# A change to a kernel

A Trainium2 kernel in raw Bass. Each change is traced through the code before it is run; then its result is given, and at the end why.

## The inputs

From the reference program:

~~~python
D_MODEL = 1024
BATCH = 1
SEQ = 512
DEPTH = 1
GRID_W = 64
CTX_LEN = 256
MIX_WIDTH = D_MODEL
RWKV_WIDTH = MIX_WIDTH // 2
HEAD_SIZE = 64
RWKV_HEADS = RWKV_WIDTH // HEAD_SIZE
FNET_WIDTH = MIX_WIDTH - RWKV_WIDTH
FNET_GROUPS = 8
FNET_GROUP_W = FNET_WIDTH // FNET_GROUPS
DECAY_LORA = 64
ICLR_LORA = 64
GATE_LORA = 128
N_DIR = 2
SHIFT_WIDTH = 3 * RWKV_WIDTH + N_DIR * (DECAY_LORA + ICLR_LORA + GATE_LORA)
IN_WIDTH = SHIFT_WIDTH + FNET_WIDTH
N_EXPERTS = 32
TOP_K = 4
D_FF = D_MODEL
SWIGLU_LIMIT = 7.0
SWIGLU_ALPHA = 1.702
EXPERT_BLOCK = 128
DEEPNORM_ALPHA = (2.0 * DEPTH) ** 0.25
DEEPNORM_BETA = (8.0 * DEPTH) ** -0.25
LN_EPS = 1e-5
GN_EPS = 64e-5
DEPTH_2 = 2
HEAD_DIM = 64
Q_BLOCK = 128
ROPE_THETA = 10000.0
EPS = 1e-6
NSA_HEADS = 8
NSA_KV_GROUPS = 2
NSA_CMP_LEN = 32
NSA_CMP_STRIDE = 16
NSA_CMP_HIDDEN = 128
NSA_SEL_LEN = 64
NSA_SEL_TOPK = 16
NSA_WINDOW = 512
FORCE_SCORE = 1e9
NSA_WIDTH = NSA_HEADS * HEAD_DIM
NSA_KV_WIDTH = NSA_KV_GROUPS * HEAD_DIM
def setup_inputs(seed=0):
    out = dict(first_inputs(seed))
    for name, value in second_inputs(seed + 1).items():
        if name != "x":
            out[name + "_2"] = value
    return out
def setup_inputs(seed=0):
    import zlib
    import numpy as np
    out = dict(_drawn_inputs(seed))
    spreads = {}
    factors = {'c_ctx': 2.88,
     'b_ada': 3.591,
     'w2_decay': 8.0,
     'a0': 3.39,
     'a2_iclr': 3.948,
     'r_k': 7.457,
     'k_k': 5.135,
     'k_a': 5.708,
     'gn_g': 8.0,
     'gn_b': 8.0,
     'b_fno': 8.0,
     'b_router': 8.0,
     'b1': 8.0,
     'b2': 8.0,
     'norm_g_2': 3.075,
     'mem_norm_g_2': 8.0,
     'nsa_q_norm_2': 8.0,
     'nsa_k_norm_2': 8.0,
     'cmp_pe_k_2': 8.0,
     'cmp_pe_v_2': 4.24,
     'fox_q_norm_2': 8.0,
     'fox_k_norm_2': 8.0,
     'mem_q_norm_2': 8.0,
     'mem_k_norm_2': 8.0}
    for name, (base, spread) in spreads.items():
        noise = np.random.default_rng([zlib.crc32(name.encode()), seed]).standard_normal(out[name].shape)
        drawn = base * np.exp(spread * noise) if base else spread * noise
        out[name] = __import__('jax').numpy.asarray(drawn.astype(out[name].dtype))
    for name, factor in factors.items():
        out[name] = (out[name] * factor).astype(out[name].dtype)
    return out
~~~

## The kernel

This version passes the check below. Parts that the changes do not touch are left out, as marked.

~~~python
from contextlib import ExitStack, contextmanager
import numpy as np
import concourse.bass as bass
from concourse import mybir
F32 = mybir.dt.float32
F32R = mybir.dt.float32r
I32 = mybir.dt.int32
U32 = mybir.dt.uint32
ALU = mybir.AluOpType
ACT = mybir.ActivationFunctionType
AX_X = mybir.AxisListType.X
P = 128
# ... lines 13 to 16 left out
TT = SEQ // P
ALLT = SEQ + CTX
TA = ALLT // P
# ... lines 20 to 22 left out
HS = 64
# ... lines 24 to 44 left out
NCMP = 31
# ... lines 46 to 50 left out
def constants():
# ... lines 52 to 85 left out
    ok = (n[None, :] < NCMP) & (n[None, :] * 16 + 31 <= t[:, None])
    def rows(a):
# ... lines 88 to 90 left out
    half = 32
# ... lines 92 to 141 left out
def bc(ap, axis, n):
    ap = ap.unsqueeze(axis)
    shape = list(ap.shape)
    shape[axis] = n
    return ap.to_broadcast(shape)
# ... lines 147 to 174 left out
def front(nc, A, ps, T, Q, ring, first_weights, H, spill):
    S = T["s"]
    nq = 4
    ada_names = [f"ada_in{i}" for i in range(len(ring))]
    with stage(nc, *ada_names, "lat_in", "ctx_in", "tab_in", "col_in", "ln_in", "c_in", "w_first", "sig_ready", "wide_ready", "prod", "part_out",
# ... lines 180 to 189 left out
        groups = [(t, h) for t in range(TA) for h in range(2)]
# ... lines 191 to 211 left out
        def _(act):
# ... lines 213 to 222 left out
            for v, ts in enumerate((slice(0, TT), slice(TT, TA))):
                act.wait_ge(var_ready, v + 1)
                act.activation(mv[:, ts, 1], mv[:, ts, 1], ACT.Sqrt).then_inc(root_ready, 1)
# ... lines 226 to 230 left out
            def part_kept(n):
                act.wait_ge(prod, n + 1)
                if n >= 2:
                    act.wait_ge(cols, n - 1)
# ... lines 235 to 243 left out
            act.wait_ge(turned_out, len(groups))
# ... lines 245 to 257 left out
        def _(dve):
# ... lines 259 to 268 left out
            def rows_scaled(v):
# ... lines 270 to 272 left out
                for t in parts[v]:
                    dve.tensor_scalar(x[:, t, :], x[:, t, :], mv[:, t, 0:1], mv[:, t, 1:2], ALU.subtract, ALU.mult).then_inc(scaled, 1)
# ... lines 275 to 279 left out
            dve.tensor_reduce(Q["sel"][:, :], S("ident").rearrange("p (j q) -> p q j", q=32)[:, 0:2, :], AX_X, ALU.add).then_inc(sel_ready, 1)
# ... lines 281 to 288 left out
            dve.wait_ge(cols, nq)
# ... lines 290 to 295 left out
            dve.wait_ge(turned_out, len(groups))
            for i, (v, k) in enumerate(jobs):
# ... lines 298 to 300 left out
                dve.tensor_tensor(result(v, k, "lo"), h, result(v, k, "hi").bitcast(F32), ALU.subtract).then_inc(lo_done, 1)
# ... lines 302 to 305 left out
        def _(pe):
# ... lines 307 to 321 left out
            def columns(n):
# ... lines 323 to 326 left out
                last.then_inc(cols, 1)
# ... lines 328 to 356 left out
def project_in(nc, A, bank, T, H, ring, whi, wlo, F, rows_out, cleared):
# ... lines 358 to 360 left out
    with stage(nc, *names, "mu_in", "mu_ready", "lat", "ctx", "padded", "kept", "dve_step", "padded_used", "shift_done", "squashed", "w_hi", "w_lo",
# ... lines 362 to 445 left out
        def _(dve):
# ... lines 447 to 449 left out
            def lower_weights(j):
                dve.wait_ge(w_hi, j + 1)
                dve.tensor_tensor(wlo[j // 2 % nb][:, :, (j % 2) * P:(j % 2) * P + P], piece(j), whi[j % 2].bitcast(F32), ALU.subtract).then_inc(w_lo, 1)
# ... lines 453 to 481 left out
def load_head(sp, A, rows, weights, l, c, memt, landed):
    sp.dma_start(rows[:, :, :], memt[l]).then_inc(landed, 16)
# ... lines 484 to 494 left out
def rwkv_prepare(nc, A, ps, T, W, c, memt, kvrows, kv1_in):
    S = T["s"]
# ... lines 497 to 500 left out
    with stage(nc, "low", "sig", "sq_in", "sumsq", "capped", "root", "inverse", "spread", "exp_in", "exps", "rk_ready", "rk_sum",
# ... lines 502 to 504 left out
        groups = [(lambda t: v[:, t * P:(t + 1) * P], W["vrow"][:, ts, :], ts) for ts in parts]
# ... lines 506 to 520 left out
        def _(pe):
# ... lines 522 to 527 left out
            def turn_rows(g):
                src, _, ts = groups[g]
# ... lines 530 to 572 left out
        def _(act):
            def rows_out(g):
                _, dst, ts = groups[g]
                act.wait_ge(turned, g + 1)
                act.activation(dst, ps[:, T_BANKS[g % 4], 0:(ts.stop - ts.start) * P].rearrange("p (a b) -> p a b", b=P), ACT.Copy).then_inc(turned_out, 1)
# ... lines 578 to 590 left out
            for d in range(2):
# ... lines 592 to 594 left out
                act.activation(W["lw"][:, d, :], W["ci"][:, d, :], ACT.Exp, scale=-DECAY).then_inc(act_step, 1)
                act.wait_ge(act_step, d + 1)
                act.activation(W["ci"][:, d, :], W["ci"][:, d, :], ACT.Exp, scale=DECAY).then_inc(exps, 1)
# ... lines 598 to 605 left out
            act.wait_ge(turned_out, len(groups))
        @block.vector
        def _(dve):
            done = Chain(dve, dve_step)
            done(dve.tensor_scalar(W["kk"][:, :], k, par[:, 6:7], None, ALU.mult))
            for d in range(2):
# ... lines 612 to 616 left out
                if d == 0:
                    dve.tensor_tensor(W["e1"][:, d, :], ci, lw, ALU.subtract).then_inc(exp_in, 1)
# ... lines 619 to 626 left out
            dve.reciprocal(W["inv"][:, :], W["inv"][:, :]).then_inc(inverse, 1)
# ... lines 628 to 648 left out
def rwkv_chunks(nc, ps, T, W):
    S = T["s"]
# ... lines 651 to 672 left out
    with stage(nc, "eyes", "scores", "masked", "near", "started", "y_prod", "y_out", "x_prod", "x_out", "t_prod", "t_out", "akv", "akv_out",
# ... lines 674 to 683 left out
        def _(pe):
            def tokens(tt, c2):
                return slice(tt * P + CH * c2, tt * P + CH * c2 + CH)
            def score(g):
                for d in range(2):
# ... lines 689 to 696 left out
                    mm.then_inc(scores, 1)
            def score_context(g):
# ... lines 699 to 707 left out
                mm.then_inc(scores, 1)
# ... lines 709 to 857 left out
        def _(dve):
            done = Chain(dve, dve_step)
            def begin(g):
                if g < LAT:
                    for d in range(2):
                        dve.wait_ge(scores, 2 * g + d + 1)
# ... lines 864 to 868 left out
                else:
                    dve.wait_ge(scores, 2 * LAT + 1)
# ... lines 871 to 916 left out
def load_modulation(sp, A, W, c, ada_in):
    w = A["w_ada"][0].rearrange("(k p) n -> p k n", p=P)
    for q in range(2):
        at = (4 + 2 * c + q) * 512
        for half in range(2):
            sp.dma_start(W["ada"][2 * q + half], w[:, 4 * half:4 * half + 4, at:at + 512]).then_inc(ada_in, 16)
    at = (4 + 2 * c) * 512
    sp.dma_start(W["adab"][:, :], A["b_ada"][:, at:at + 1024]).then_inc(ada_in, 16)
def rwkv_scan(nc, A, ps, T, W, c, memt, kv0_in, ada_in):
# ... lines 926 to 929 left out
    with stage(nc, "zeroed", "moved0", "moved1", "state0", "state1", "seen", "added", "based") as (
# ... lines 931 to 937 left out
        def _(pool):
# ... lines 939 to 944 left out
            rows = W["base"][:, :].rearrange("p (g s) -> p g s", s=P)
            pool.tensor_tensor(rows, rows, bc(T["gnb"][:, c * P:(c + 1) * P], 1, 8), ALU.add).then_inc(based, 1)
# ... lines 947 to 983 left out
    S = T["s"]
# ... lines 985 to 1058 left out
def fourier(nc, A, ps, T, B, Y, memt):
    F = T["b"]
    halves = SEQ // 2
    with stage(nc, "folded", "folded_out", "chan", "chan_out", "pos", "pos_out", "mem_in", "mg_in", "mt", "mt_out", "mean_in", "root", "memt_kept",
# ... lines 1063 to 1098 left out
        def _(pe):
# ... lines 1100 to 1103 left out
            for i in range(2 * TT):
# ... lines 1105 to 1109 left out
                for j in range(4):
                    rows = T["fT"][:, j, :].rearrange("p (h q r) -> p r h q", h=2, r=2)[:, tt // 2, tt % 2, :]
# ... lines 1112 to 1147 left out
def mix_out(nc, A, ps, T, spill, H, K, N, kvrows, mods, mods_kept):
    S = T["s"]
    with stage(nc, "w_in0", "w_in1", "w_in2", "w_in3", "x_in", "gate_in", "mod_in", "row_hi", "row_lo", "hi_done", "lo_done", "prod", "dve_step", "pool_step",
# ... lines 1151 to 1156 left out
        def _(sp):
# ... lines 1158 to 1168 left out
            sp.dma_start(N["shift"][:, :], mods[0, D:2 * D].partition_broadcast(P)).then_inc(mod_in, 16)
# ... lines 1170 to 1174 left out
            done(pool.tensor_tensor(N["both"][:, :], N["bias"][:, :], N["scale"][:, :], ALU.mult))
            done(pool.tensor_tensor(N["shift"][:, :], N["shift"][:, :], N["both"][:, :], ALU.add))
# ... lines 1177 to 1203 left out
        def _(dve):
            done = Chain(dve, dve_step)
            for j in range(4):
                at = slice(2 * j, 2 * j + 2)
                dve.wait_ge(row_hi, j + 1)
                dve.tensor_tensor(H["lo"][:, at, :], T["mixT"][:, at, :], H["hi"][:, at, :].bitcast(F32), ALU.subtract).then_inc(row_lo, 1)
            for q in range(4):
                dve.wait_ge(hi_done, q + 1)
                dve.tensor_tensor(K["lo"][q][:, :, :], K["raw"][q][:, :, :], K["hi"][q][:, :, :].bitcast(F32), ALU.subtract).then_inc(lo_done, 1)
# ... lines 1213 to 1225 left out
            for n in range(2):
                cut = slice(n * 512, (n + 1) * 512)
# ... lines 1228 to 1232 left out
def settle(nc, A, ps, T, R, M, N, spill, rows_in, raw_in, stored, kmt):
    S = T["s"]
# ... lines 1235 to 1238 left out
    with stage(nc, "b_in", "var_ready", "root_ready", "scaled", "normed", "taken", "h_ready", "kept", "saved", "turned", "ht_out", "high", "pool_step",
# ... lines 1240 to 1258 left out
        def _(pool):
# ... lines 1260 to 1268 left out
            for i in (1, 3):
                lo = slice(E * i, E * i + E)
                done(pool.tensor_tensor(M["b12"][lo, :], N["b1r"][lo, :], M["b12"][lo, :].bitcast(F32), ALU.subtract))
        @block.tensor
        def _(pe):
            def turn_rows(t):
# ... lines 1275 to 1277 left out
                for k in range(KD):
                    mm = pe.transpose(ps[:, 2 * (t % 2) + k // 4, (k % 4) * P:(k % 4) * P + P], h[:, t, k * P:(k + 1) * P], S("ident"))
# ... lines 1280 to 1286 left out
            for i in range(2 * LAYERS):
                for j in range(2):
                    for m in range(2):
                        at = (2 * (i % 2) + j) * P
                        mm = pe.transpose(ps[:, 4 + i, (2 * j + m) * P:(2 * j + m + 1) * P], N["kvr"][:, 2 * (i // 2) + m, at:at + P], S("ident"))
# ... lines 1292 to 1313 left out
            for tt in range(TT):
                last = pe.transpose(ps[0:E, 6, tt * P:(tt + 1) * P], R["gates"][:, tt, :], S("ident"))
            last.then_inc(gt_turned, 1)
            pe.wait_ge(listed, 1)
            for j in range(JK):
                for lanes in (slice(0, 64), slice(64, P)):
# ... lines 1320 to 1322 left out
        def _(act):
# ... lines 1324 to 1344 left out
            act.activation(T["g4"][:, :, :], T["g4"][:, :, :], ACT.Exp).then_inc(e4, 1)
# ... lines 1346 to 1350 left out
        def _(dve):
# ... lines 1352 to 1356 left out
            done(dve.reciprocal(mv[:, :, 1], mv[:, :, 1]))
            dve.scalar_tensor_tensor(out=N["minus"][:, :], in0=mv[:, :, 0], scalar=-1.0, in1=mv[:, :, 1], op0=ALU.mult, op1=ALU.mult).then_inc(scaled, 1)
            for t in range(TT):
# ... lines 1360 to 1362 left out
                dve.tensor_tensor(h[:, t, :], h[:, t, :], N["shift"][:, :], ALU.add).then_inc(h_ready, 1)
# ... lines 1364 to 1368 left out
            dve.tensor_tensor(T["g4"][:, :, :], R["m8"][:, :, 0:TOPK], bc(R["m8"][:, :, 0], 2, TOPK), ALU.subtract).then_inc(top, 1)
# ... lines 1370 to 1380 left out
            dve.tensor_reduce(R["sel"][:, :, :], by_expert, AX_X, ALU.add).then_inc(sel, 1)
            dve.wait_ge(e4, 1)
            done(dve.tensor_reduce(R["sum4"][:, :], T["g4"][:, :, :], AX_X, ALU.add))
            done(dve.reciprocal(R["sum4"][:, :], R["sum4"][:, :]))
# ... lines 1385 to 1387 left out
            dve.tensor_reduce(R["gates"][:, :, :], part_by, AX_X, ALU.add).then_inc(gated, 1)
# ... lines 1389 to 1393 left out
            done(dve.tensor_reduce(R["nblk"][:, :], R["over"][:, :, :], AX_X, ALU.add))
# ... lines 1395 to 1399 left out
            done(dve.tensor_reduce(key, pairs, AX_X, ALU.add))
            done(dve.tensor_tensor(place, bc(S("turn"), 2, E), bc(key, 1, E), ALU.is_equal))
            done(dve.tensor_tensor(pairs, place, bc(R["nblk"][:, :], 1, E), ALU.mult))
            done(dve.tensor_reduce(R["nblk"][:, :], pairs, AX_X, ALU.add))
            done(dve.tensor_tensor_scan(key, S("ones")[:, 0:E], R["nblk"][:, :], 0.0, ALU.mult, ALU.add))
            done(dve.tensor_tensor(key, key, R["nblk"][:, :], ALU.subtract))
            done(dve.tensor_tensor(pairs, place.rearrange("p j e -> p e j"), bc(key, 1, E), ALU.mult))
            done(dve.tensor_reduce(R["first"][:, :], pairs, AX_X, ALU.add))
            def chosen(dst, per_token_expert):
                done(dve.tensor_tensor(part, eq, per_token_expert, ALU.mult))
                done(dve.tensor_reduce(dst, R["part"][:, :, :], AX_X, ALU.add))
# ... lines 1411 to 1415 left out
            done(dve.tensor_reduce(R["low"][:, :], R["over"][:, 0:JK, :], AX_X, ALU.add))
# ... lines 1417 to 1424 left out
            done(dve.tensor_reduce(key, pairs, AX_X, ALU.add))
# ... lines 1426 to 1434 left out
def experts(nc, A, ps, T, R, M, raw_in, stored, cleared, gathered, rows_in, rows_out):
    S = T["s"]
# ... lines 1437 to 1441 left out
    with stage(nc, "used", "indexed", "picked", "bias_done", "turned", "x_out", "biased", "mixed", "sig", "acted", "at", "at_out",
# ... lines 1443 to 1502 left out
        def _(pe):
# ... lines 1504 to 1508 left out
            def turn_rows(w):
                pe.wait_ge(gathered, w * 16 + 16)
                for k in range(KD // 2):
                    for half, rows in enumerate((slice(0, HT), slice(HT, P))):
                        o, x, eye = ps[:, TURNED + half, k * HT:(k + 1) * HT], M["xrow"][rows, k * P:(k + 1) * P], S("ident")[rows, rows]
                        mm = pe.transpose(o, x, eye) if k + half else pe.matmul(o, x, eye, start=True, stop=True)
# ... lines 1515 to 1520 left out
            def expert(i, j):
                e = i * EU + j
                with pe.Fori(0, blocks_of(pe, e)) as _:
                    w = now()
                    def piece(s):
                        slot, turn_no = (NP * j + s) % NS, (NP * j + s) // NS
                        pe.wait_ge(raw_in[slot], i * (16 * EU * NP // NS) + (16 * turn_no + 16))
                        for k in range(2):
                            kk = 2 * (s % 4) + k
                            for h in range(2):
                                part = slice(HT * h, HT * h + HT)
# ... lines 1532 to 1537 left out
                    def turn_act(p):
                        pe.wait_ge(acted, 2 * w + p + 1)
                        for i2 in range(2):
                            o, x = ps[:, ROWS_T, (2 * p + i2) * P:(2 * p + i2 + 1) * P], M["arow"][:, p, i2 * P:(i2 + 1) * P]
                            if p:
                                mm = pe.transpose(o, x, S("ident"))
                                continue
                            for part in (slice(0, HT), slice(HT, P)):
                                mm = pe.matmul(o[part, :], x[:, part], S("ident"), start=True, stop=True)
# ... lines 1547 to 1633 left out
def combine(nc, A, ps, T, x, G, spill, rows, rows_out, mods):
    S = T["s"]
    with stage(nc, "x_in", "par_in", "b2_in", "weighed", "summed", "var_ready", "root_ready", "dve_step") as (
# ... lines 1637 to 1645 left out
        def _(pool):
            for j in range(TT * TOPK):
                pool.indirect_dma_start(G["row"][:, j, :], None, rows_out, bass.IndirectOffsetOnAxis(ap=T["slot"][:, j:j + 1], axis=0)).then_inc(rows[j // TOPK], 16)
        @block.tensor
        def _(pe):
            pe.wait_ge(b2_in, 16)
            for tt in range(TT):
                for half in range(2):
                    pe.matmul(ps[:, 2 * tt + half, :], T["gT"][:, tt * P:(tt + 1) * P], G["b2"][:, half * 512:(half + 1) * 512],
                              start=True, stop=False)
            pe.wait_ge(weighed, TT * TOPK)
            for tt in range(TT):
                pe.wait_ge(rows[tt], 16 * TOPK)
                for half in range(2):
                    for k in range(TOPK):
                        mm = pe.matmul(ps[:, 2 * tt + half, :], G["weight"][:, TOPK * tt + k, :],
                                       G["row"][:, TOPK * tt + k, half * 512:(half + 1) * 512], start=False, stop=(k == TOPK - 1))
# ... lines 1663 to 1671 left out
        def _(dve):
# ... lines 1673 to 1685 left out
            def norm(t):
                dve.wait_ge(root_ready, t + 1)
                done(dve.reciprocal(mv[:, t, 1:2], mv[:, t, 1:2]))
                done(dve.tensor_scalar(x[:, t, :], x[:, t, :], mv[:, t, 0:1], mv[:, t, 1:2], ALU.subtract, ALU.mult))
                done(dve.tensor_tensor(x[:, t, :], x[:, t, :], G["gain"][:, :], ALU.mult))
                done(dve.tensor_tensor(x[:, t, :], x[:, t, :], G["bias"][:, :], ALU.add))
            for j in range(TT * TOPK):
                dve.tensor_scalar(G["weight"][:, j, :], S("ident"), T["g4"][:, j // TOPK, j % TOPK:j % TOPK + 1], None, ALU.mult).then_inc(weighed, 1)
# ... lines 1694 to 1698 left out
def project_z(nc, A, l, ps, T, L, x, X, ss, Z, silu, sg, sq, r, hi_t, lo_t, raw, hi, lo):
    S = T["s"]
# ... lines 1701 to 1716 left out
    with stage(nc, *[f"raw_in{i}" for i in range(nr)], "hi_done", "lo_done", "used", "prod", "prod_out", "sig", "silu_out", "mean_in", "root", "dve_step",
# ... lines 1718 to 1738 left out
        def _(pe):
            for t in range(TT):
                pe.wait_ge(h_ready, t + 1)
                for k in range(KD):
                    last = pe.transpose(ps[:, 2 * t + k // 4, (k % 4) * P:(k % 4) * P + P], X["h"][:, t, k * P:(k + 1) * P], S("ident"))
# ... lines 1744 to 1781 left out
        def _(act):
            def high(q):
# ... lines 1784 to 1792 left out
                cut = (slice(None), slice(None), slice(0, width[q // parts]))
# ... lines 1794 to 1826 left out
        def _(dve):
            done = Chain(dve, dve_step)
            def squares(j):
# ... lines 1830 to 1832 left out
                s4 = sq[:, 0:t * h * size].rearrange("p (t h s) -> p t h s", t=t, h=h)
                done(dve.tensor_tensor(s4, v, v, ALU.mult))
                done(dve.tensor_reduce(r[:, 0:t * h].rearrange("p (t h) -> p t h", t=t), s4, AX_X, ALU.add))
                dve.tensor_scalar(r[:, 0:t * h], r[:, 0:t * h], 1.0 / size, RMS_EPS, ALU.mult, ALU.add).then_inc(mean_in, 1)
            def scaled(j):
# ... lines 1838 to 1840 left out
                done(dve.reciprocal(r[:, 0:t * h], r[:, 0:t * h]))
# ... lines 1842 to 1845 left out
            def rope(v):
# ... lines 1847 to 1858 left out
                dve.tensor_tensor(x1, x1, t2, ALU.subtract)
                done(dve.tensor_tensor(x2, x2, t1, ALU.add))
            def low(q):
# ... lines 1862 to 1864 left out
                if q // parts in (0, nrow):
                    for k in range(step):
                        r4, h4, l4 = by_pair(q, k)
                        last = dve.tensor_tensor(l4, r4, h4.bitcast(F32), ALU.subtract)
                    last.then_inc(lo_done, 1)
                    return
                cut = (slice(None), slice(None), slice(0, width[q // parts]))
                dve.tensor_tensor(lo[q % nh][cut], raw[q % nr][cut], hi[q % nh][cut].bitcast(F32), ALU.subtract).then_inc(lo_done, 1)
# ... lines 1873 to 1875 left out
            def low_rows(t):
                dve.wait_ge(row_hi, t + 1)
                at = slice(t * P, (t + 1) * P)
                dve.tensor_tensor(lo_t[:, :, at], turned_tile(t), hi_t[:, :, at].bitcast(F32), ALU.subtract).then_inc(row_lo, 1)
# ... lines 1880 to 1882 left out
            done(dve.reciprocal(ss[:, 0:TT], ss[:, 0:TT]))
# ... lines 1884 to 1910 left out
def compressed(nc, ps, T, L, Z, r, loads):
    S = T["s"]
    s4 = Z["cp"][:, :, :].rearrange("p t (h n) -> p t h n", n=32)
    s3 = Z["cp"][:, :, :].rearrange("p t (h n) -> p (t h) n", n=32)
    groups = [slice(g * HS, (g + 1) * HS) for g in range(2)]
    with stage(nc, "pe_t", "pe_out", "blk", "hid", "sg", "silu", "hid_t", "hid_out", "two", "two_out", "k_mean", "k_root", "k_normed", "kc_t", "kc_out",
               "scores", "shifted", "expd", "probs", "pt", "pt_out", "dve_step", "loaded") as (
            block, pe_t, pe_out, blk, hid, sg, silu, hid_t, hid_out, two, two_out, k_mean, k_root, k_normed, kc_t, kc_out,
            scores, shifted, expd, probs, pt, pt_out, dve_step, loaded):
# ... lines 1920 to 1926 left out
        def _(pe):
            for i in range(2):
                last = pe.transpose(ps[:, 0, i * 32:(i + 1) * 32], L["pe"][:, i, :, :].rearrange("p g d -> p (g d)"), S("ident")[0:32, 0:32])
            last.then_inc(pe_t, 1)
            for l in range(32):
                pe.wait_ge(blk, 2 + 2 * (l // 16))
                for i in range(2):
                    for g, rows in enumerate(groups):
                        at = 32 * (2 * i + g)
                        last = pe.matmul(ps[at:at + 32, 1, 0:P], Z["blk"][rows, i, l, :], L["cw1"](i, l)[rows, :], start=(l == 0), stop=(l == 31))
            last.then_inc(hid, 1)
            pe.wait_ge(silu, 1)
            pe.transpose(ps[:, 2, 0:P], Z["hrow"][:, :], S("ident")).then_inc(hid_t, 1)
            pe.wait_ge(hid_out, 1)
            for g, cols in enumerate(groups):
                pe.matmul(ps[0:32, 5, cols], Z["hid"][:, 0, g, :], L["cw2"][:, 0, :], start=True, stop=True)
                for o in range(4):
                    last = pe.matmul(ps[32 * o:32 * o + 32, 6, cols], Z["hid"][:, 1, g, :], L["cw2"][:, 1, :], start=True, stop=True)
            last.then_inc(two, 1)
            pe.wait_ge(k_normed, 1)
            pe.transpose(ps[:, 7, 0:32], Z["kcr"][:, :], S("ident")[0:32, 0:32]).then_inc(kc_t, 1)
# ... lines 1948 to 1963 stand in the diff
            act.activation(Z["peT"][:, :, :], ps[:, 0, 0:64].rearrange("p (i l) -> p i l", i=2), ACT.Copy).then_inc(pe_out, 1)
            act.wait_ge(hid, 1)
            act.activation(Z["hsg"][:, :], ps[:, 1, 0:P], ACT.Sigmoid).then_inc(sg, 1)
            act.wait_ge(two, 1)
            act.activation(Z["kcr"][:, :], ps[0:32, 5, 0:P], ACT.Copy).then_inc(two_out, 1)
            act.activation(Z["vc"][:, :], ps[:, 6, 0:P], ACT.Copy).then_inc(two_out, 1)
            act.wait_ge(k_mean, 1)
# ... lines 1971 to 1981 stand in the diff
            done(dve.memset(Z["blk"][:, :, :, NCMP:32], 0.0))
            dve.wait_ge(pe_out, 1)
            for half in range(2):
                for i, src in enumerate((Z["kcT"], Z["vcT"])):
                    v = src[:, :].rearrange("p (n s) -> p s n", s=16)
                    at = slice(16 * half, 16 * half + 16)
                    dve.tensor_tensor(Z["blk"][:, i, at, 0:NCMP], v[:, :, half:NCMP + half], bc(Z["peT"][:, i, at], 2, NCMP), ALU.add).then_inc(blk, 1)
            dve.wait_ge(sg, 1)
            dve.tensor_tensor(Z["hrow"][:, :], ps[:, 1, 0:P], Z["hsg"][:, :], ALU.mult).then_inc(silu, 1)
            dve.wait_ge(hid_t, 1)
            dve.tensor_copy(Z["hid"][:, :, :, :], ps[:, 2, 0:P].rearrange("p (i g n) -> p i g n", i=2, g=2)).then_inc(hid_out, 1)
            kc3 = Z["kcr"][:, :].rearrange("p (g s) -> p g s", s=HS)
            sq3 = Z["kcs"][:, :].rearrange("p (g s) -> p g s", s=HS)
            dve.wait_ge(two_out, 1)
            done(dve.tensor_tensor(sq3, kc3, kc3, ALU.mult))
            done(dve.tensor_reduce(r[0:32, 0:2], sq3, AX_X, ALU.add))
            dve.tensor_scalar(r[0:32, 0:2], r[0:32, 0:2], 1.0 / HS, RMS_EPS, ALU.mult, ALU.add).then_inc(k_mean, 1)
            dve.wait_ge(k_root, 1)
# ... lines 2000 to 2022 stand in the diff
    with stage(nc, "scores", "top", "expd", "normed", "pt", "pt_out", "pv", "o_out", "dve_step", "loaded") as (
            block, scores, top, expd, normed, pt, pt_out, pv, o_out, dve_step, loaded):
        @block.sync
        def _(sp):
            for dst, src in loads:
                sp.dma_start(dst, src).then_inc(loaded, 16)
            if loads:
                sp.wait_ge(loaded, 16 * len(loads))
        n = len(units)
        ends = {u["out"]: i for i, u in enumerate(units)}
        starts = {}
        for i, u in enumerate(units):
            starts.setdefault(u["out"], i)
        @block.tensor
        def _(pe):
            def score(i):
                u = units[i]
                banks = [ps[:, (i % 2) * 2 + x, :] for x in range(2)]
                if i >= 2:
                    pe.wait_ge(expd, 2 * (i - 1))
# ... lines 2043 to 2047 left out
                mm.then_inc(scores, 1)
            def turn_probs(i):
                pe.wait_ge(normed, i + 1)
                if i >= 1:
                    pe.wait_ge(pt_out, i)
                for x in range(2):
                    for b in range(units[i]["n"] // P):
                        mm = pe.transpose(ps[:, 4 + x, b * P:(b + 1) * P], Z["p"][:, i % NB, x, b * P:(b + 1) * P], S("ident"))
                mm.then_inc(pt, 1)
            def values(i):
# ... lines 2058 to 2064 left out
                pe.wait_ge(pt_out, i + 1)
# ... lines 2066 to 2081 left out
        def _(act):
            def exponentials(i):
                u = units[i]
                act.wait_ge(top, i + 1)
                if i >= NB:
                    act.wait_ge(pt, i - NB + 1)
                for x in range(2):
                    act.activation(Z["p"][:, i % NB, x, 0:u["n"]], ps[:, (i % 2) * 2 + x, 0:u["n"]], ACT.Exp, bias=Z["nm"][:, i % 4, x:x + 1],
                                   accum_out=Z["sum"][:, i % 4, x:x + 1]).then_inc(expd, 1)
            def turned_out(i):
                u = units[i]
                act.wait_ge(pt, i + 1)
                if i >= 2:
                    act.wait_ge(pv, i - 1)
                act.activation(Z["pT"][:, i % 2, :, 0:u["n"]], ps[:, 4:6, 0:u["n"]], ACT.Copy).then_inc(pt_out, 1)
# ... lines 2097 to 2101 left out
        @block.vector
        def _(dve):
            done = Chain(dve, dve_step)
            def maximum(i):
                u = units[i]
                dve.wait_ge(scores, i + 1)
                done(dve.tensor_reduce(Z["mx"][:, i % 4, :], ps[:, (i % 2) * 2:(i % 2) * 2 + 2, 0:u["n"]], AX_X, ALU.max))
                dve.tensor_scalar(Z["nm"][:, i % 4, :], Z["mx"][:, i % 4, :], -1.0, None, ALU.mult).then_inc(top, 1)
            def normalise(i):
                u = units[i]
                rs = Z["rs"][:, i % 4, :]
                dve.wait_ge(expd, 2 * i + 2)
                done(dve.reciprocal(rs, Z["sum"][:, i % 4, :]))
                if u["gate"] is not None:
                    done(dve.tensor_tensor(rs, rs, u["gate"], ALU.mult))
                for x in range(2):
                    p = Z["p"][:, i % NB, x, 0:u["n"]]
# ... lines 2119 to 2128 stand in the diff
                    o = outs[units[i]["out"]]
                    dve.tensor_tensor(o["to"], o["from"], o["silu"], ALU.mult).then_inc(o_out, 1)
def turn_and_forget(nc, ps, bank, T, Z, L, groups):
    S = T["s"]
    F_BANK = 4
    with stage(nc, "turned", "evac_v", "evac_a", "eased", "sq", "logf", "cum", "blank", "cum_out", "low_out", "dve_step") as (
            block, turned, evac_v, evac_a, eased, sq, logf, cum, blank, cum_out, low_out, dve_step):
        f = Z["zb"][:, :, 280:288]
        total = ps[0:8, F_BANK, :]
        rows = ((0, 0), (64, 0), (0, 1), (64, 1))
        def placed(g):
            dst = groups[g][1]
            src = bank[g % 4][0:dst.shape[0], 0:dst.size() // dst.shape[0]]
            return dst, src if dst.ndim == 2 else src.rearrange("p (a b) -> p a b", a=dst.shape[1])
        @block.tensor
        def _(pe):
            def turn_group(g):
                if g >= 4:
                    pe.wait_ge(evac_v if g % 2 == 0 else evac_a, (g - 4) // 2 + 1)
                for i, src in enumerate(groups[g][0]):
                    last = pe.transpose(bank[g % 4][:, i * P:(i + 1) * P], src, S("ident"))
# ... lines 2150 to 2158 left out
            for g in range(8, len(groups)):
                turn_group(g)
        @block.scalar
        def _(act):
# ... lines 2163 to 2167 left out
            act.activation(Z["lf"][:, 1, :, :], Z["lf"][:, 1, :, :], ACT.Exp).then_inc(sq, 1)
# ... lines 2169 to 2178 left out
            for at, sign in rows:
                act.activation(Z["cc"][at:at + 8, sign, :], total, ACT.Copy, scale=-1.0 if sign else 1.0).then_inc(cum_out, 1)
            for g in range(13, len(groups), 2):
# ... lines 2182 to 2184 left out
        def _(dve):
# ... lines 2186 to 2197 left out
            dve.tensor_tensor(Z["lf"][:, 0, :, :], Z["lf"][:, 0, :, :], Z["lf"][:, 1, :, :], ALU.subtract).then_inc(logf, 1)
# ... lines 2199 to 2205 left out
            for at, sign in rows:
                high = Z["cc"][0:8, sign, :].bitcast(F32)
                if sign == 0:
                    dve.tensor_tensor(Z["cc"][at + 32:at + 40, 0, :], total, high, ALU.subtract).then_inc(low_out, 1)
                else:
                    dve.scalar_tensor_tensor(out=Z["cc"][at + 32:at + 40, 1, :], in0=total, scalar=-1.0, in1=high,
                                             op0=ALU.mult, op1=ALU.subtract).then_inc(low_out, 1)
            for g in range(14, len(groups), 2):
                out(g)
            dve.wait_ge(low_out, 4)
def finish(nc, A, ps, T, U, l, x, oT, raw, hi, lo):
# ... lines 2217 to 2225 left out
    with stage(nc, *[f"raw_in{i}" for i in range(nr)], "hi_done", "lo_done", "used", "gates", "branch", "sg", "mul", "o_hi", "o_lo", "summed",
# ... lines 2227 to 2230 left out
        def _(sp):
            for q in range(ahead, every):
# ... lines 2233 to 2245 left out
                elif b == 0:
                    for g in range(2):
                        half = A[names[0]][l].rearrange("(g r d) n -> g d r n", g=2, r=4)[g][:, :, n * 512:(n + 1) * 512]
                        sp.dma_start(to[g * HS:(g + 1) * HS, :, :], half).then_inc(raw_in[q % nr], 16)
# ... lines 2250 to 2254 left out
        def _(pe):
# ... lines 2256 to 2259 left out
            def merged(q, tt):
# ... lines 2261 to 2270 left out
                for k in range(4):
                    kk, at = base + k, slice(tt * P, (tt + 1) * P)
# ... lines 2273 to 2279 left out
            def turn_columns(n):
                for k in range(4):
                    for tt in range(TT):
                        at = (4 * n + k) * P
                        mm = pe.transpose(ps[:, 4 * n + k, tt * P:(tt + 1) * P], U["u"][:, tt, at:at + P], T["s"]("ident"))
                    mm.then_inc(u_turned, 1)
            def out_piece(i):
# ... lines 2287 to 2289 left out
                for k, m in order:
                    kk, at = 4 * part + k, slice(m * P, (m + 1) * P)
# ... lines 2292 to 2351 left out
        def _(dve):
            done = Chain(dve, dve_step)
            def low(q):
# ... lines 2355 to 2357 left out
                dve.tensor_tensor(lo[q % nh], raw[q % nr], hi[q % nh].bitcast(F32), ALU.subtract).then_inc(lo_done, 1)
            def low_columns(n):
                for k in range(4 * n, 4 * n + 4):
                    dve.wait_ge(u_hi, k + 1)
                    dve.tensor_tensor(U["ol"][:, k, :], ps[:, k, :], U["oh"][:, k, :].bitcast(F32), ALU.subtract).then_inc(u_lo, 1)
# ... lines 2363 to 2388 left out
            for i, c in enumerate(ORDER):
                dve.wait_ge(o_hi, i + 1)
                dve.tensor_tensor(U["ol"][:, c:c + 2, :], oT[:, c:c + 2, :], U["oh"][:, c:c + 2, :].bitcast(F32), ALU.subtract).then_inc(o_lo, 1)
# ... lines 2392 to 2423 left out
def tiles4(dst, src, cols, nt):
    out = []
    for c in range(cols):
        for t0 in range(0, nt, 4):
            ts = range(t0, min(t0 + 4, nt))
            out.append(([src(t, c) for t in ts], dst[:, c, t0 * P:(t0 + len(ts)) * P]))
    return out
def program(nc, A, out):
# ... lines 2432 to 2438 left out
    with ExitStack() as top:
        def sb(ctx, name, shape, dt=F32):
            return ctx.enter_context(nc.sbuf_tensor(name, shape, dt))
        top.enter_context(nc.allow_non_contiguous_dma(reason="vectors of a few thousand elements, channel by partition"))
        psum = top.enter_context(nc.psum_tensor("ps", [P, 8, 512], F32))
        ps = psum[:, :, :]
        bank = [psum[:, i, :] for i in range(8)]
# ... lines 2446 to 2457 left out
        rows = [top.enter_context(nc.semaphore(f"rows_back{i}")) for i in range(TT)]
        T["onerow"] = sb(top, "onerow", [1, P])
        T["memrs"] = sb(top, "memrs", [P, 2])
        ident = T["s"]("ident")
        N = {"stats": sb(top, "stats1", [P, 96]), "minus": sb(top, "minus1", [P, TT])}
        at = RING_AT + (LATE_SLOTS + EARLY) * 8192
        for n, shape in {"kvr": [P, 2 * LAYERS, 512], "x1": [P, TT, D], "hT": [P, KD, SEQ], "gain": [P, D], "bias": [P, D], "scale": [P, D], "shift": [P, D]}.items():
# ... lines 2465 to 2569 left out
        with ExitStack() as route:
# ... lines 2571 to 2594 left out
            with ExitStack() as s:
                G = {n: sb(s, "c_" + n, shape) for n, shape in {"row": [P, TT * TOPK, D], "weight": [P, TT * TOPK, P], "gate": [P, D], "gain": [P, D], "bias": [P, D], "b2": [E, D],
                                                                "stats": [P, 96]}.items()}
                combine(nc, A, ps, T, x, G, spill, rows, rows_out, mods)
        T["mask"] = sb(top, "mask", [P, 2, P], F32R)
        T["headrow"] = sb(top, "headrow", [P, 8], F32R)
        with stage(nc, "copied") as (block, copied):
            @block.vector
            def _(dve):
                dve.tensor_copy(T["mask"][:, 0, :], ident).then_inc(copied, 1)
# ... lines 2605 to 2612 left out
        for sem in [gathered, kv0_in, kv1_in, ada_in, mods_kept, stored, cleared] + raw_in + rows:
            nc.gpsimd.sem_clear(sem)
        settle_stages(nc)
def layer(nc, A, ps, bank, T, x, l, sb, kvrows, kmt):
    S = T["s"]
    ident = S("ident")
    with ExitStack() as lay:
# ... lines 2620 to 2625 left out
        with ExitStack() as zs:
# ... lines 2627 to 2632 left out
            with ExitStack() as s:
                X = {n: sb(s, "in_" + n, shape) for n, shape in {"h": [P, TT, D], "ng": [P, D], "tmp": [P, D]}.items()}
# ... lines 2635 to 2638 left out
            for n in ("qT", "fqT", "fkT", "mqT"):
# ... lines 2640 to 2642 left out
            groups = []
            for n, a in (("fqT", 1024), ("fkT", 1536), ("mqT", 2048), ("qT", 0)):
                groups += tiles4(Z[n], lambda t, c, a=a: za[:, t, a + c * P:a + (c + 1) * P], 4, TT)
            for n, a in (("vcT", 512), ("kcT", 640), ("ksT", 768), ("kwT", 896)):
                groups.append(([za[:, t, a:a + P] for t in range(TT)], Z[n][:, :]))
# ... lines 2648 to 2674 left out
            with ExitStack() as fox:
                Z["lf"] = sb(fox, "lf", [P, 2, TT, 8])
                Z["cc"] = sb(fox, "cc", [P, 2, SEQ], F32R)
                turn_and_forget(nc, ps, bank, T, Z, L, groups)
                common(fox, "fox")
                units, outs = [], []
                for c in range(4):
                    outs.append(result(c, 4 + c))
                    for i in range(TT):
                        n = (i + 1) * P
                        unit = {"n": n, "gate": None, "out": c, "joint": None, "lanes": []}
                        for side in range(2):
                            at, h = slice(HS * side, HS * side + HS), 2 * c + side
# ... lines 2688 to 2696 left out
            with ExitStack() as nsa:
                Z["cpT"] = sb(nsa, "cpT", [P, 2, SEQ])
                Z["vc"] = sb(nsa, "vc", [P, P])
                with ExitStack() as s:
                    Z["blk"] = spare[:, 0:2048].rearrange("p (i l n) -> p i l n", i=2, l=32)
                    Z["cp"] = spare[:, 9216:10240].rearrange("p (t n) -> p t n", t=TT)
                    Z["hrow"], Z["hsg"] = spare[:, 2048:2048 + P], spare[:, 2048 + P:2048 + 2 * P]
                    for n, shape in {"hid": [P, 2, 2, 32], "peT": [P, 2, 32], "kcr": [32, P], "kcs": [32, P], "kc": [P, 32], "cm": [P, 1, 32]}.items():
# ... lines 2705 to 2709 left out
                for rr in range(4):
                    lanes = [slice(g * HS, (g + 1) * HS) for g in range(2)]
                    outs.append(result(rr, rr, [(ps[lanes[g], 6 + rr % 2, :], Z["vc"][32 * rr:32 * rr + 32, lanes[g]], Z["cpT"][32 * rr:32 * rr + 32, g, :])
                                                for g in range(2)]))
                    for i in range(TT):
                        for kT, va, b in ((Z["ksT"], 0, 1), (Z["kwT"], 128, 2)):
                            n = (i + 1) * P
                            units.append({
                                "n": n, "gate": gates[:, i, rr, b, :], "out": rr, "joint": None,
                                "lanes": [{"q": Z["qT"][at, rr, i * P:n], "k": kT[at, 0:n], "extra": [masked(i)],
                                           "v": [zb[:, kb, va + g * HS:va + (g + 1) * HS] for kb in range(i + 1)],
                                           "o": ps[at, 6 + rr % 2, i * P:n], "start": False, "stop": i == TT - 1 and b == 2}
# ... lines 2722 to 2763 left out
~~~

## The check

Each version is built for the chip and then run in the instruction-level simulator with its race detector on. The run must end, and the outputs must be finite and agree with the reference within bounds. A version can fail by a data race, a semaphore race, a deadlock, NaN or inf, wrong values, a read of memory that it has not written, or a refusal by the build. The simulator fills memory that was never written with NaN and refuses most reads of bytes that still belong to an earlier tile.

## Change 1, to the kernel above

~~~diff
--- before.py
+++ after.py
@@ -1948,16 +1948,19 @@
             pe.wait_ge(kc_out, 1)
             pe.wait_ge(two_out, 2)
             for tt in range(TT):
-                for h in range(8):
-                    g, rr = h // 4, h % 4
-                    last = pe.matmul(ps[:, 4 * g + tt, rr * 32:(rr + 1) * 32], Z["qT"][groups[g], rr, tt * P:(tt + 1) * P], Z["kc"][groups[g], :],
-                                     start=True, stop=True)
-            last.then_inc(scores, 1)
-            pe.wait_ge(probs, 1)
+                for rr in range(4):
+                    for g in range(2):
+                        last = pe.matmul(ps[:, 4 * g + tt, rr * 32:(rr + 1) * 32], Z["qT"][groups[g], rr, tt * P:(tt + 1) * P], Z["kc"][groups[g], :],
+                                         start=True, stop=True)
+                if tt % 2 == 1:
+                    last.then_inc(scores, 1)
             for tt in range(TT):
+                if tt % 2 == 0:
+                    pe.wait_ge(probs, tt // 2 + 1)
                 for g in range(2):
                     last = pe.transpose(ps[:, 2 + g, tt * P:(tt + 1) * P], Z["cp"][:, tt, g * P:(g + 1) * P], S("ident"))
-            last.then_inc(pt, 1)
+                if tt % 2 == 1:
+                    last.then_inc(pt, 1)
         @block.scalar
         def _(act):
             act.wait_ge(pe_t, 1)
@@ -1971,11 +1974,15 @@
             act.activation(r[0:32, 0:2], r[0:32, 0:2], ACT.Sqrt).then_inc(k_root, 1)
             act.wait_ge(kc_t, 1)
             act.activation(Z["kc"][:, :], ps[:, 7, 0:32], ACT.Copy).then_inc(kc_out, 1)
-            act.wait_ge(shifted, 1)
-            act.activation(s3, s3, ACT.Exp).then_inc(expd, 1)
-            act.wait_ge(pt, 1)
-            act.activation(Z["cpT"][:, :, :], ps[:, 2:4, :], ACT.Copy).then_inc(pt_out, 1)
-            act.wait_ge(pt_out, 1)
+            for half in range(2):
+                rows = s3[:, 16 * half:16 * half + 16, :]
+                act.wait_ge(shifted, half + 1)
+                act.activation(rows, rows, ACT.Exp).then_inc(expd, 1)
+            for half in range(2):
+                cols = slice(256 * half, 256 * half + 256)
+                act.wait_ge(pt, half + 1)
+                act.activation(Z["cpT"][:, :, cols], ps[:, 2:4, cols], ACT.Copy).then_inc(pt_out, 1)
+            act.wait_ge(pt_out, 2)
         @block.vector
         def _(dve):
             done = Chain(dve, dve_step)
@@ -2000,23 +2007,33 @@
             done(dve.reciprocal(r[0:32, 0:2], r[0:32, 0:2]))
             done(dve.tensor_tensor(kc3, kc3, bc(r[0:32, 0:2], 2, HS), ALU.mult))
             dve.tensor_tensor(kc3, kc3, bc(L["kg"][0:32, 0, :], 1, 2), ALU.mult).then_inc(k_normed, 1)
-            dve.wait_ge(scores, 1)
             add = S("cmpadd").rearrange("p (t n) -> p t n", t=TT)
             ok = S("cmpok").rearrange("p (t n) -> p t n", t=TT)
-            for g in range(2):
-                done(dve.tensor_tensor(s4[:, :, 4 * g:4 * g + 4, :], ps[:, 4 * g:4 * g + 4, 0:P].rearrange("p t (r n) -> p t r n", r=4),
-                                       bc(add, 2, 4), ALU.add))
-            done(dve.tensor_reduce(Z["cm"][:, 0, :], s3, AX_X, ALU.max))
-            dve.tensor_tensor(s3, s3, bc(Z["cm"][:, 0, :], 2, 32), ALU.subtract).then_inc(shifted, 1)
-            dve.wait_ge(expd, 1)
-            done(dve.tensor_tensor(s4, s4, bc(ok, 2, 8), ALU.mult))
-            done(dve.tensor_reduce(Z["cm"][:, 0, :], s3, AX_X, ALU.add))
-            done(dve.tensor_scalar(Z["cm"][:, 0, :], Z["cm"][:, 0, :], 1e-30, None, ALU.max))
-            done(dve.reciprocal(Z["cm"][:, 0, :], Z["cm"][:, 0, :]))
             g0 = Z["gate"][:, :, :].rearrange("p t (h b) -> p t h b", b=3)[:, :, :, 0]
-            c3 = Z["cm"][:, 0, :].rearrange("p (t h) -> p t h", t=TT)
-            done(dve.tensor_tensor(c3, c3, g0, ALU.mult))
-            dve.tensor_tensor(s3, s3, bc(Z["cm"][:, 0, :], 2, 32), ALU.mult).then_inc(probs, 1)
+            def shift(half):
+                ts = slice(2 * half, 2 * half + 2)
+                rows, cm = s3[:, 16 * half:16 * half + 16, :], Z["cm"][:, 0, 16 * half:16 * half + 16]
+                dve.wait_ge(scores, half + 1)
+                for g in range(2):
+                    done(dve.tensor_tensor(s4[:, ts, 4 * g:4 * g + 4, :], ps[:, 4 * g + 2 * half:4 * g + 2 * half + 2, 0:P].rearrange("p t (r n) -> p t r n", r=4),
+                                           bc(add[:, ts, :], 2, 4), ALU.add))
+                done(dve.tensor_reduce(cm, rows, AX_X, ALU.max))
+                dve.tensor_tensor(rows, rows, bc(cm, 2, 32), ALU.subtract).then_inc(shifted, 1)
+            def weigh(half):
+                ts = slice(2 * half, 2 * half + 2)
+                rows, cm = s3[:, 16 * half:16 * half + 16, :], Z["cm"][:, 0, 16 * half:16 * half + 16]
+                dve.wait_ge(expd, half + 1)
+                done(dve.tensor_tensor(s4[:, ts, :, :], s4[:, ts, :, :], bc(ok[:, ts, :], 2, 8), ALU.mult))
+                done(dve.tensor_reduce(cm, rows, AX_X, ALU.add))
+                done(dve.tensor_scalar(cm, cm, 1e-30, None, ALU.max))
+                done(dve.reciprocal(cm, cm))
+                c3 = cm.rearrange("p (t h) -> p t h", t=2)
+                done(dve.tensor_tensor(c3, c3, g0[:, ts, :], ALU.mult))
+                dve.tensor_tensor(rows, rows, bc(cm, 2, 32), ALU.mult).then_inc(probs, 1)
+            shift(0)
+            shift(1)
+            weigh(0)
+            weigh(1)
 def attention(nc, ps, T, Z, units, outs, loads=()):
     S = T["s"]
     NB = 3
@@ -2119,10 +2136,10 @@
                     mm = dve.tensor_scalar(p, p, rs[:, x:x + 1], None, ALU.mult)
                 mm.then_inc(normed, 1)
             for t in range(n + 4):
+                if 0 <= t - 1 < n:
+                    normalise(t - 1)
                 if t < n:
                     maximum(t)
-                if 0 <= t - 1 < n:
-                    normalise(t - 1)
                 i = t - 4
                 if i >= 0 and ends[units[i]["out"]] == i:
                     dve.wait_ge(pv, i + 1)
~~~

### Trace

1. The hunks, in order.
- Hunk 1 (`compressed`, PE): swaps the score loop to `rr` outer, `g` inner; increments `scores` after tt = 1 and tt = 3; waits `probs` >= 1 before tt = 0 and >= 2 before tt = 2 of the transposes; increments `pt` after tt = 1 and tt = 3. Touches banks `4 * g + tt` (0 to 7), banks 2 and 3, `Z["cp"]`.
- Hunk 2 (ACT): the Exp on `s3` is split into rows 0:16 and 16:32, with waits `shifted` 1, 2; the copy from `ps[:, 2:4, cols]` to `Z["cpT"]` is split into columns 0:256 and 256:512, with waits `pt` 1, 2; the final wait is `pt_out` >= 2.
- Hunk 3 (DVE): `shift(half)` and `weigh(half)` act on tiles `2 * half` and `2 * half + 1`, `cm` columns 16 * half onward; order shift(0), shift(1), weigh(0), weigh(1).
- Hunk 4 (`attention`, DVE): `normalise(t - 1)` now precedes `maximum(t)`.

2. Shapes and indices. `Z["cp"]` is 1024 columns as [P, 4, 256]; `s4` is [P, 4, 8, 32], `s3` is [P, 32, 32] with row index t * 8 + h. Rows 0:16 are t = 0, 1; rows 16:32 are t = 2, 3, matching `ts`. `Z["cm"]` is [P, 1, 32], so `cm` has 16 columns and `c3` is [P, 2, 8], matching `g0[:, ts, :]`. In `shift`, banks `4 * g + 2 * half` and the next: half 0 reads 0, 1, 4, 5; half 1 reads 2, 3, 6, 7. These equal `4 * g + tt` for the tiles of `ts`. All indices agree. Each DVE instruction has one PSUM input.

3. Semaphore counts. `scores`: 2 increments from PE, waits 1 and 2. `shifted`: 2 from DVE, waits 1, 2. `expd`: 2 from ACT, waits 1, 2. `probs`: 2 from DVE, waits 1, 2. `pt`: 2 from PE, waits 1, 2. `pt_out`: 2 from ACT, wait 2. Each semaphore has one producing engine, so a given value can only come from one increment. The chain scores, shifted, expd, probs, pt, pt_out runs forward without a cycle: PE issues all score matmuls before its first `probs` wait, and DVE issues both shifts before its first `expd` wait.

4. Score matmuls against `shift(0)`. After `scores` = 1 DVE reads banks 0, 1, 4, 5 while PE writes tt = 2, 3 into banks 2, 6, 3, 7. The sets are disjoint. The increment rides on the last matmul of tt = 1; the Trainium skill, "TensorE: Matmul & The Clock Gate", states that matmuls finish in program order, so it covers the earlier ones.

5. Row tiles. With `g` inner, consecutive matmuls alternate between partitions 0:64 and 64:128, which are different row tiles. Do they write one bank? For tt = 0, g = 0 writes bank 0 and g = 1 bank 4; for tt = 3, banks 3 and 7. Bank `4 * g + tt` belongs to one `g` only, so each bank sees a single row tile. Each matmul has `start=True, stop=True` on its own 32 columns; nothing accumulates, and clearing bits leaves the data.

6. First transposes against `shift(1)`. The transposes for tt = 0, 1 write banks 2 and 3, which hold scores read by `shift(1)`. PE waits `probs` >= 1, raised by the last instruction of `weigh(0)`. In `shift(1)` both PSUM reads are wrapped in `done(...)`, and the shift precedes `weigh(0)` on DVE. The definition of `Chain` is left out; as used, it is the engine's step-by-step wait, which puts those reads before the increment. On the printed lines this is ordered.

7. SBUF accesses to `Z["cp"]` and `cm`. ACT's Exp on rows 0:16 runs beside `shift(1)` on rows 16:32: disjoint bytes. `weigh(0)` writes rows 0:16 after `expd` >= 1, which follows `shifted` >= 1 and so also the read of `cm` in `shift(0)`. PE reads `Z["cp"][:, 0:2]` after `probs` >= 1 while `weigh(1)` writes t = 2, 3: again separate columns. PE reads t = 2, 3 after `probs` >= 2.

8. The copy to `cpT` against the second transposes. PE sequence: wait `probs` >= 1; tt = 0 writes `ps[:, 2, 0:128]` and `ps[:, 3, 0:128]`; tt = 1 writes columns 128:256 of both banks and raises `pt` to 1; wait `probs` >= 2; tt = 2 writes columns 256:384 of banks 2 and 3; tt = 3 writes 384:512, `pt` = 2. ACT: `act.wait_ge(pt, half + 1)` with half = 0, then reads `ps[:, 2:4, 0:256]`, all 128 partitions. Is the tt = 2 transpose ordered with that read? PE's only wait before it is `probs` >= 2, from `weigh(1)`. That waits `expd` >= 2, the second Exp, which comes before the copy on ACT; nothing links the copy to `probs`. `pt_out` is waited on only by ACT (`act.wait_ge(pt_out, 2)`); PE has no such wait in the hunk. In the other direction, the copy waits `pt` >= 1, not 2. So a ScalarE read of banks 2 and 3 and TensorE writes to the same banks, all four quadrants, have no order. The columns differ, but the Trainium skill, "PSUM — Partial Sum Buffer", states that two engines on one bank × quadrant collide even at disjoint columns, and that guarding goes by bank × quadrant, not by address. Before the change the single copy waited for all eight transposes. This is a PSUM bank conflict, missing from the semaphore graph on every schedule.

9. Second copy. It waits `pt` >= 2, after PE's last write in the stage; the two copies write disjoint columns of `Z["cpT"]`. No further hazard.

10. Hunk 4. For t = 0: `maximum(0)` only. For t = 1: `normalise(0)` waits `expd` >= 2, which needs `exponentials(0)`, which needs `top` >= 1 from `maximum(0)`, issued already. For a middle t = 5: `normalise(4)` needs `top` >= 5 from `maximum(4)`, issued at t = 4; then `maximum(5)` needs `scores` >= 6, whose `score(5)` waits `expd` >= 8, met earlier. At t = n: `normalise(n - 1)` only. Slots `i % 4` of `mx`, `nm`, `rs`, `sum` differ between units t - 1 and t. Could `exponentials(t - 1)` depend on `maximum(t)`? The issue order on PE and ACT is left out, so a cycle there cannot be traced; the printed waits show none.

11. Weighing. Steps 2 to 7, 9 and 10 close or show nothing on the printed lines. Step 8 shows an unordered ACT read and PE write on banks 2 and 3 in `compressed`. The order of the stage calls is partly left out, but the missing order holds whenever the stage runs. The accesses touch different bytes, so a pass remains possible if the conflict is judged by bytes only; the check names bank conflicts as races. The forecast is a data race by PSUM bank conflict.

Verdict before the run: it fails with a data race (chance of passing: 12 in 100).

### Result

The version failed with a data race.

~~~text
PsumBankConflict: PSUM bank conflict (core 0): PE WRITE(ps) and the earlier Activation READ(ps) both use PSUM bank 2, partitions 0-31, and nothing orders them: the earlier instruction is Activation instruction #1019 and engine PE is only synchronized with Activation instructions through #1018.
Prior Instruction I-16637 : ACT Activation wait:S[pt_1]>=1 out=[dt.float32@cpT_set:[[1024, 128], [512, 2], [1, 256]]] in=[dt.float32@ps_set+1024:[[4096, 128], [512, 2], [1, 256]], 0, 1, 0] func=ActivationFunctionType.Copy  update:S[pt_out_1]++1
Current Instruction I-16615 :  PE Matmult wait:S[probs_1]>=2 out=[dt.float32@ps_set+1280:[[4096, 128], [1, 128]]] in=[dt.float32@small_set:[[1524, 128], [1, 128]], dt.float32@za_set+9728:[[10240, 128], [1, 128]]] start_tensor_calc=True stop_tensor_calc=True is_transpose=True tile_size=(128, 128) tile_position=(0, 0) 
~~~

## Trying a fix

Step 8 found this: instruction #1019 is the copy that waits `pt_1` >= 1, and the PE transpose writing at offset 1280 is tt = 2, g = 0, in bank 2. PE must wait for `pt_out` >= 1 before that transpose, which keeps both halves split.

~~~diff
--- before.py
+++ after.py
@@ -1958,4 +1958,6 @@
                 if tt % 2 == 0:
                     pe.wait_ge(probs, tt // 2 + 1)
+                if tt == 2:
+                    pe.wait_ge(pt_out, 1)
                 for g in range(2):
                     last = pe.transpose(ps[:, 2 + g, tt * P:(tt + 1) * P], Z["cp"][:, tt, g * P:(g + 1) * P], S("ident"))
~~~

The first copy's completion now precedes every PE write for tt = 2 and 3 to banks 2 and 3. No cycle arises: that copy needs only `pt` >= 1, raised earlier on PE, and the Exps before it need only the two shifts. The second `pt_out` increment follows `pt` >= 2, hence the new wait. The remaining risk is hunk 4 of `attention`, whose PE and ACT issue order is left out. Chance of passing: 90 in 100.

The patched version passed the check.

The run confirms that `pe.wait_ge(pt_out, 1)` orders the pair without a deadlock; the patched version was not run on a chip. It cures the fault and keeps both halves split, but gives up the overlap of the first copy with the tt = 2 and 3 transposes. A first copy that waits for `pt` >= 2 would also order them, but would lose its early start. Hunk 4 passed only together with the rest.

## Why change 1 failed

The deciding rule is in the Trainium skill, "PSUM — Partial Sum Buffer": two engines on one bank × quadrant collide even on disjoint columns. Before the change, `pt` rose only after the last transpose, so its count of 1 covered every PE write that the copy could meet.

A chip would be harmed if the two overlap (not run): that page reports a `PSUM_COLLISION` error and mostly wrong data for the colliding reader.

The trace in hindsight. Step 8 decided it, and it holds. Two clauses overstate. Step 2 gives each DVE instruction one PSUM input, while in the changed lines only the `ALU.add` instructions in `shift` read PSUM, with one such input each. Step 11 says that the check names bank conflicts as races, while the printed check lists a data race and a semaphore race and does not mention bank conflicts; it is the result that counts this conflict as one. Step 11's doubt about judging by bytes is settled: the conflict was reported although the columns differ. Step 6 rested on the left-out `Chain`, and step 10 on the left-out issue order in `attention`; the patched version keeps `shift`, `weigh` and the swapped `normalise` order, so in the simulator neither gave a race or a deadlock.

To carry over. When one PSUM evacuation is split into halves that overlap with the TensorE writes of the next half, check that the halves use different banks or different quadrants, or that semaphores order each copy against every PE write to its bank × quadrant, for example by a PE wait on the copy's semaphore; disjoint columns of one bank × quadrant do not separate the engines.
